# A change to a kernel

A Trainium2 kernel in Tile. Each change is traced through the code before it is run; then its result is given, and at the end why.

## The inputs

From the reference program:

~~~python
D_MODEL = 1024
BATCH = 1
SEQ = 256
DEPTH = 2
D_MIX = D_MODEL
SB_HEAD_DIM = 64
SB_HEADS = (D_MIX // 2) // SB_HEAD_DIM
SB_WIDTH = SB_HEADS * SB_HEAD_DIM
SB_BLOCK = 128
GLA_HEADS = 4
GLA_DV = (D_MIX // 2) // GLA_HEADS
GLA_DK = GLA_DV // 2
GLA_K_WIDTH = GLA_HEADS * GLA_DK
GLA_V_WIDTH = GLA_HEADS * GLA_DV
GLA_RANK = 16
GLA_GATE_NORM = 16.0
GLA_CHUNK = 64
D_IN_PROJ = 3 * SB_WIDTH + 2 * GLA_K_WIDTH + 2 * GLA_V_WIDTH + GLA_RANK
N_GROUPS = 4
EXPERTS_PER_GROUP = 8
TOP_K_IN_GROUP = 2
D_EXPERT = 256
N_MOD = 6
EPS = 1e-6
MIX_WIDTH = D_MODEL
LRU_WIDTH = MIX_WIDTH // 2
LRU_BLOCKS = 8
LRU_BLOCK_DIM = LRU_WIDTH // LRU_BLOCKS
CONV_WIDTH = 4
LRU_C = 8.0
N_HEADS = 8
HEAD_DIM = (MIX_WIDTH - LRU_WIDTH) // N_HEADS
N_KV = 2
Q_PER_KV = N_HEADS // N_KV
NSA_WIDTH = N_HEADS * HEAD_DIM
KV_WIDTH = N_KV * HEAD_DIM
N_BRANCHES = 3
CMP_BLOCK = 32
CMP_STRIDE = 16
SEL_BLOCK = 64
SEL_TOPN = 16
WINDOW = 512
Q_BLOCK = 128
FORCE_BONUS = 1e4
NEG = -1e30
PEER_HEADS = 8
def setup_inputs(seed=0):
    out = dict(first_inputs(seed))
    for name, value in second_inputs(seed + 1).items():
        if name != "x":
            out[name + "_2"] = value
    return out
def setup_inputs(seed=0):
    import zlib
    import numpy as np
    out = dict(_drawn_inputs(seed))
    spreads = {}
    factors = {'norm_mix': 2.733,
     'b_gk': 2.932,
     'q_gain': 8.0,
     'k_gain': 4.769,
     'gla_gain': 4.872,
     'b_router_grp': 11.707,
     'b_router_exp': 3.533,
     'lru_ba_2': 28.909,
     'lru_bx_2': 8.0,
     'cmp_pos_k_2': 30.392,
     'cmpk_b1_2': 48.414,
     'cmpk_b2_2': 64.0,
     'cmp_pos_v_2': 4.316,
     'cmpv_b1_2': 6.258,
     'cmpv_b2_2': 4.376,
     'gn_lru_g_2': 14.565,
     'gn_nsa_g_2': 15.355}
    for name, (base, spread) in spreads.items():
        noise = np.random.default_rng([zlib.crc32(name.encode()), seed]).standard_normal(out[name].shape)
        drawn = base * np.exp(spread * noise) if base else spread * noise
        out[name] = __import__('jax').numpy.asarray(drawn.astype(out[name].dtype))
    for name, factor in factors.items():
        out[name] = (out[name] * factor).astype(out[name].dtype)
    return out
~~~

## The kernel

This version passes the check below. Parts that the changes do not touch are left out, as marked.

~~~python
# ... lines 1 to 3 stand in the diff
import concourse.bass as bass
import concourse.tile as tile
from concourse import mybir
F32 = mybir.dt.float32
F32R = mybir.dt.float32r
F16 = mybir.dt.float16
BF16 = mybir.dt.bfloat16
I32 = mybir.dt.int32
U32 = mybir.dt.uint32
AF = mybir.ActivationFunctionType
ALU = mybir.AluOpType
PSUM = bass.MemoryType.PSUM
DRAM = bass.MemoryType.DRAM
P, T, D, KT, SL = 128, 256, 1024, 8, 64
BIG = 1.0e30
ALPHA = 4.0 ** 0.25
GATE = 4096.0
RAWM = 10
ON_PE = 3
ADA_PE = 3
NORM_AT = 10
class Blank:
    def __getattr__(s, name):
        return s
    def __call__(s, *a, **k):
        return s
    __getitem__ = __add__ = __radd__ = __gt__ = __call__
    def __enter__(s):
        return s
    def __exit__(s, *a):
        return False
class Order:
    def __init__(s):
        s.items, s.end, s.backs = [], 0, []
    def pop(s, srcs, kind, ahead=None):
        s.items.append((srcs, kind))
# ... lines 40 to 48 stand in the diff
        s.end = len(s.items)
# ... lines 50 to 61 stand in the diff
        assert s.at == s.end
# ... lines 63 to 96 stand in the diff
        if n < 0:
            a, b, c = (q.rearrange("p (k n) -> p k n", k=2)[:, :, :-n] for q in (t, h, l))
        else:
            a, b, c = (q[:, :n] for q in (t, h, l))
        if whole:
            engine.tensor_copy(b, a)
        else:
            nc.scalar.activation(b, a, AF.Copy)
        if engine is None:
# ... lines 106 to 111 stand in the diff
                s.issue(j, engine, whole)
    def pop(s, srcs, kind, ahead=None):
# ... lines 114 to 131 stand in the diff
        s.width, s.wait, s.live, s.part = width, [], [], 0.0
    def add(s, *gens):
        s.wait.extend(gens)
    def tick(s, rate=1.0):
        s.part += rate
        while s.part >= 1.0:
            s.part -= 1.0
            if s.wait and len(s.live) < s.width:
                s.live.append(s.wait.pop(0))
            for g in s.live[::-1]:
                if next(g, s) is s:
                    s.live.remove(g)
    def drain(s):
        while s.wait or s.live:
            s.tick()
        s.part = 0.0
class Fill:
    def __init__(s):
        s.todo, s.over = [], 0.0
    def add(s, cost, f):
        s.todo.append((cost, f))
    def steps(s, n, cost, gen):
        for _ in range(n):
            s.add(cost, lambda: next(gen, None))
    def run(s, us):
        spent = s.over
        while s.todo and spent < us:
            c, f = s.todo.pop(0)
            f()
            spent += c
        s.over = max(spent - us, 0.0) if s.todo else 0.0
        return spent
class Net:
    def __init__(s, tc, A, ctx):
        s.tc, s.nc, s.A, s.ctx = tc, tc.nc, A, ctx
        s.dry = isinstance(tc, Blank)
    def bank(s):
        return s.psum.tile([P, 512], F32, name="bank", tag="bank", bufs=4)
    def pair(s):
        return s.psum.tile([P, 2, 512], F32, name="pair", tag="pair", bufs=2)
    def split(s, src, h, l):
        s.nc.scalar.activation(h, src, AF.Copy)
        s.nc.vector.tensor_tensor(l, src, h.bitcast(F32), op=ALU.subtract)
    def mm3(s, out, lh, ll, rh, rl, start, stop):
        mm = s.nc.tensor.matmul
        return [mm(out, lhsT=lh, rhs=rh, start=start, stop=False, skip_group_check=True),
                mm(out, lhsT=lh, rhs=rl, start=False, stop=False, skip_group_check=True),
                mm(out, lhsT=ll, rhs=rh, start=False, stop=stop, skip_group_check=True)]
    def mm(s, out, lhsT, rhs, start=True, stop=True):
        s.nc.tensor.matmul(out, lhsT=lhsT, rhs=rhs, start=start, stop=stop, skip_group_check=True)
    def rsqrt(s, out, in_, scale, eps_tile):
        s.nc.scalar.activation(out, in_, AF.Ln, bias=eps_tile, scale=scale)
        s.nc.scalar.activation(out, out, AF.Exp, scale=-0.5)
    def open_x(s, src):
        s.xpool = s.tc.alloc_tile_pool(name="xpool", bufs=1, side="right", reuse_waits="tile")
        s.X = s.xpool.tile([P, 2, D], F32, name="X")
        s.nc.gpsimd.dma_start(s.X, src)
    def close_x(s, dst):
        for tt in range(2):
            s.nc.sync.dma_start(dst[:, tt], s.X[:, tt])
        s.xpool.release()
    def table(s, name):
        s.nc.scalar.preload_act_table_set(name)
    def setup(s):
        nc, tc, ctx = s.nc, s.tc, s.ctx
        s.const = ctx.enter_context(tc.tile_pool(name="const", bufs=1))
        s.psum = ctx.enter_context(tc.tile_pool(name="psum", bufs=1, space=PSUM))
        c = s.const
        def mk(shape, name, dt=F32):
            return c.tile(shape, dt, name=name)
        s.ident = mk([P, P], "ident")
        nc.gpsimd.memset(s.ident, 0.0)
        nc.gpsimd.affine_select(s.ident, s.ident, pattern=[[-1, P]], compare_op=ALU.not_equal, fill=1.0,
                                base=0, channel_multiplier=1)
        s.ones = mk([P, P], "ones")
        nc.vector.memset(s.ones, 1.0)
        s.eps6 = mk([P, 1], "eps6")
        nc.vector.memset(s.eps6, 1e-6)
        s.eps6x64 = mk([P, 1], "eps6x64")
        nc.vector.memset(s.eps6x64, 64e-6)
# ... lines 212 to 216 left out
    def chunk_fm(s, src, xh, xl, tick=None):
        acc = s.pair().rearrange("p b (m t) -> p b m t", m=2)
        for i in range(4):
            h, l = s.st.pop(*src(i))
# ... lines 221 to 231 left out
    def chunk_tm(s, src, xh, xl, n=512, tick=None):
        acc = s.pair()
        for i in range(4):
            h, l = s.st.pop(*src(i))
# ... lines 236 to 246 left out
    def setup1(s):
# ... lines 248 to 258 left out
        nc.gpsimd.affine_select(s.negtri, s.negtri, pattern=[[-1, P]], compare_op=ALU.is_ge, fill=0.0,
                                base=0, channel_multiplier=1)
# ... lines 261 to 264 left out
        nc.gpsimd.affine_select(s.causal, s.causal, pattern=[[1, P]], compare_op=ALU.is_gt, fill=0.0,
                                base=0, channel_multiplier=-1)
        s.sbbias = mk([P, 384], "sbbias")
        nc.gpsimd.memset(s.sbbias, 0.0)
        for o in (0, 256):
            nc.gpsimd.affine_select(s.sbbias[:, o:o + P], s.sbbias[:, o:o + P], pattern=[[1, P]],
                                    compare_op=ALU.is_gt, fill=-BIG, base=0, channel_multiplier=-1)
# ... lines 272 to 276 left out
        nc.gpsimd.affine_select(s.gmask, s.blk, pattern=[[1, P]], compare_op=ALU.is_ge, fill=0.0,
                                base=0, channel_multiplier=-1)
# ... lines 279 to 286 left out
        s.adas, s.reduces, s.modulated, s.updated = Side(1), Side(1), set(), set()
# ... lines 288 to 293 left out
    def w_ada(s, l, j, k):
        return [(lambda t: t, s.A["w_ada"][l, k * P:(k + 1) * P, j * D:(j + 1) * D])], "plain"
# ... lines 296 to 313 left out
    def ada_pe(s, l, j, n):
# ... lines 315 to 318 left out
        for k in range(n):
            t = s.st.pop(*s.w_ada(l, j, k))
# ... lines 321 to 325 left out
    def ada(s, l, j):
# ... lines 327 to 329 left out
        for k in range(first, KT):
            t = s.st.pop(*s.w_ada(l, j, k))
# ... lines 332 to 339 left out
        if j == 5:
            while l not in s.updated:
                yield
        s.reduces.add(s.ada_reduce(l, j, acc))
    def ada_start(s):
        nc = s.nc
        b = s.pair()
        accs = [s.c1.tile([P, D], F32, name="adaacc", tag="adaacc", bufs=2) for _ in range(2)]
        seen = set()
# ... lines 349 to 352 left out
        tiles = [(0, k) for k in range(8)] + [(1, k) for k in range(ON_PE, 8)]
        for k in range(ON_PE):
            tiles.insert(3 * k + 1, (1, k))
        for i, (j, k) in enumerate(tiles):
            t = s.st.pop(*s.w_ada(0, j, k))
# ... lines 358 to 380 left out
    def ada_reduce(s, l, j, acc):
        nc = s.nc
        for _ in range(2):
# ... lines 384 to 398 left out
    def modulate(s, *need):
        while not s.modulated >= set(need):
# ... lines 401 to 414 left out
    def transposes(s, xs):
        banks = [s.bank().rearrange("p (k t q) -> p k t q", k=2, t=2) for _ in range(4)]
# ... lines 417 to 425 left out
    def mixer1(s, l):
        nc, tc = s.nc, s.tc
        s.st.on_pool = 6
        with tc.tile_pool(name=f"mix1_{l}", bufs=1, reuse_waits="tile") as ph:
# ... lines 430 to 438 left out
            if l == 0:
                start = s.ada_start()
                next(start)
                banks = s.transposes(s.normed(ph))
                next(start)
                s.st.prepare(2, nc.gpsimd)
                next(start)
# ... lines 446 to 468 left out
            done = set()
# ... lines 470 to 476 left out
            heads.add(s.qk_norm(mk, chunk(s.chunk_fm, 1), s.col1(l, "k_gain"), s.eps6, 1.0 / 64, k, done))
            acc = chunk(s.chunk_tm, 2)
            nc.scalar.activation(v, acc, AF.Copy)
            heads.add(*(s.sb_head(sbt, h, q, k, v, oh, ol, done) for h in range(8)))
# ... lines 481 to 483 left out
            h16, l16 = (w[:, :128].rearrange("p (k n) -> p k n", k=8) for w in s.st.pop(*s.w_lr(l)))
# ... lines 485 to 503 left out
            heads.add(*(s.gla_head(mk, l, h, state, gq, gv, gr, oh, ol, done) for h in range(4)))
            acc = [s.pair(), s.pair()]
            for i in range(6):
                need = {2 * i, 2 * i + 1} if i < 4 else {4 + i}
                while not need <= done:
# ... lines 509 to 517 left out
            room = iter([four[:, i] for i in range(4)])
            then = s.gated_update(acc, s.gate, lambda: next(room))
            s.out_last("w_out", l, acc, oh, ol, then)
            next(then)
            s.updated.add(l)
    def qk_norm(s, mk, acc, gain, eps, scale, o, done=None):
# ... lines 524 to 534 left out
        if done is not None:
            done.add("k")
        yield
    def sb_head(s, sbt, h, q, k, v, oh, ol, done):
        nc = s.nc
        while "k" not in done:
# ... lines 541 to 545 left out
        e = next(sbt[0])
# ... lines 547 to 549 left out
        sp = next(sbt[1])
# ... lines 551 to 556 left out
        w = next(sbt[0])
# ... lines 558 to 565 left out
        done.add(h)
# ... lines 567 to 605 left out
    def gla_head(s, mk, l, h, state, gq, gv, gr, oh, ol, done):
# ... lines 607 to 642 left out
        done.add(8 + h)
        yield
    def out_step(s, name, l, k, acc, oh, ol):
        w = s.st.pop(*s.w_rows(name, l, k))
# ... lines 647 to 652 left out
    def out_last(s, name, l, acc, oh, ol, then=None):
        ws = [s.st.pop(*s.w_rows(name, l, k), ahead=a) for k, a in ((6, None), (7, 1))]
        s.in_parts(lambda tt, n: [q for k in (6, 7) for q in s.out_mm(k, ws[k - 6], tt, n, acc, oh, ol)], then)
    def in_parts(s, products, then):
        for tt in range(2):
            for n in range(2):
                mms = products(tt, n)
                if then is None:
# ... lines 661 to 664 left out
                read = next(then)
# ... lines 666 to 673 left out
    def setup_moe(s):
# ... lines 675 to 679 left out
        nc.gpsimd.iota(s.iota, pattern=[[1, 512]], base=0, channel_multiplier=0,
                       allow_small_or_imprecise_dtypes=True)
        s.pidx = mk([P, 1], "pidx")
        nc.gpsimd.iota(s.pidx, pattern=[[0, 1]], base=0, channel_multiplier=1,
                       allow_small_or_imprecise_dtypes=True)
        s.before = mk([P, P], "before", BF16)
# ... lines 686 to 698 left out
        s.halves, s.slot = mk([P, SL], "halves"), mk([P, 32], "slot")
        nc.gpsimd.tensor_tensor(s.halves, s.ident[:, 0:SL], s.ident[:, SL:P], op=ALU.add)
        nc.gpsimd.iota(s.slot, pattern=[[SL, 32]], base=0, channel_multiplier=1, allow_small_or_imprecise_dtypes=True)
        nc.gpsimd.iota(s.slot[SL:], pattern=[[SL, 32]], base=0, channel_multiplier=1,
# ... lines 703 to 745 left out
    def moe(s, l):
        nc, tc = s.nc, s.tc
        with tc.tile_pool(name=f"rawm_{l}", bufs=RAWM, reuse_waits="tile") as pr, \
                tc.tile_pool(name=f"moe_{l}", bufs=1, reuse_waits="tile") as pk:
            s.st.lend(pr, RAWM)
            def mkk(shape, name, dt=F32, bufs=1):
                return pk.tile(shape, dt, name=name, tag=name, bufs=bufs)
            with tc.tile_pool(name=f"moea_{l}", bufs=1, reuse_waits="tile") as pa:
                p = s.moe_plan(l, pa, mkk)
            with tc.tile_pool(name=f"moeb_{l}", bufs=1, reuse_waits="tile") as pb:
# ... lines 756 to 761 left out
    def moe_plan(s, l, ph, mkk):
# ... lines 763 to 779 left out
        def parts(tt):
# ... lines 781 to 794 left out
        parts(0)
        parts(1)
        s.st.prepare(4 + ADA_PE, nc.gpsimd)
# ... lines 798 to 802 left out
        more = s.ada_pe(l, 5, ADA_PE)
        next(more)
# ... lines 805 to 808 left out
        m, less, at = mk([P, 2, 32], "m", BF16), mk([P, 2, 32], "less", BF16), mk([P, 2, 2, 32], "at")
# ... lines 810 to 819 left out
        next(more)
        next(more)
        pos = mkk([P, 2, 2], "pos")
        nc.vector.tensor_tensor(at, oh, pb[:, 0:2, None, :].to_broadcast([P, 2, 2, 32]), op=ALU.mult)
        nc.vector.tensor_reduce(pos, at, axis=mybir.AxisListType.X, op=ALU.add)
# ... lines 825 to 862 left out
        next(weights)
        s.table("silu_and_others")
        for _ in sorted_half(0):
            pass
        rest = sorted_half(1)
        next(rest)
        gu = s.bank()
        s.gate_up(gu, hsel, 0, s.expert_weights(l, 0, 1))
        for _ in rest:
            pass
        second = s.pick(l, 1, hs, offi, mkk)
        s.gate_up(gu, hsel, 1, s.expert_weights(l, 0))
        next(weights)
        rank, ok, key = mkk([P, 2, 2], "rank"), mkk([P, 2, 2], "ok"), mkk([P, 2, 2], "key")
        nc.vector.tensor_tensor(at, oh, oc[:, 0, None, None, :].to_broadcast([P, 2, 2, 32]), op=ALU.mult)
        nc.vector.tensor_reduce(rank, at, axis=mybir.AxisListType.X, op=ALU.add)
# ... lines 879 to 881 left out
        e.tensor_scalar(key, ei, float(SL), 1.0, op0=ALU.mult, op1=ALU.add)
        e.tensor_tensor(key, key, rank, op=ALU.add)
        e.tensor_tensor(key, key, ok, op=ALU.mult)
        e.tensor_scalar(key, key, -1.0, None, op0=ALU.add)
# ... lines 886 to 895 left out
        return dict(wt=wt, rank=rank, key=key, ow=oh, oc=oc, offi=offi, hs=hs, gu=gu, hsel=second, more=more, late=late)
    def expert_weights(s, l, e, ahead=None):
        return lambda half, n: s.st.pop(*s.w_expert(("w_gate", "w_up")[n], l, e, half), ahead=ahead)
# ... lines 899 to 915 left out
    def gate_up(s, gu, hsel, half, w):
        for name in range(2):
            parts = [q.rearrange("p (k n) -> p k n", k=4) for q in w(half, name)]
            for kk in range(4):
                k = half * 4 + kk
                for i, q in enumerate(parts):
# ... lines 922 to 933 left out
    def expert_down(s, h, w, y):
        for k in range(2):
            parts = w(k)
            for n in range(2):
                for i, q in enumerate(parts):
# ... lines 939 to 946 left out
    def moe_experts(s, l, ph, mkk, p):
# ... lines 948 to 950 left out
        def weights_of_slots():
            ws, keys = mk([P, 32], "ws"), mk([P, 2, T], "keys")
            first, diag = mk([P, 4, P], "first"), mk([P, 512], "gs", bufs=2).rearrange("p (i n) -> p i n", i=4)
            for i in range(4):
# ... lines 955 to 958 left out
                nc.vector.tensor_scalar(diag[:, i], s.ident, p["key"][:, tt, c:c + 1], None, op0=ALU.mult)
# ... lines 960 to 970 left out
        def back(e):
            t, n = mk([P, T], "hot1"), s.slot[:, e:e + 1]
# ... lines 973 to 977 left out
        def add(e, tt, n):
            d = slice(n * 512, n * 512 + 512)
            mm = nc.tensor.matmul
            return [mm(acc[tt][:, n], lhsT=m[:, tt * 128:tt * 128 + 128], rhs=q[:, d], start=(e == 0 and i == 0),
                       stop=(e == 31 and i == 1), skip_group_check=True) for i, q in enumerate(y)]
        acc = [s.pair(), s.pair()]
        def down(e):
            def w(k):
                return s.st.pop(*s.w_expert_down(l, e, k))
# ... lines 987 to 1002 left out
        s.st.on_pool = 3
        for e in range(34):
# ... lines 1005 to 1013 left out
            if e == 2:
                ws, keys = next(slots)
                hot = back(0)
                next(hot)
# ... lines 1018 to 1021 left out
            if e == 1:
                slots = weights_of_slots()
                next(slots)
                next(p["more"])
            if e == 3:
                p["posi"], p["most"] = p["late"]()
            if e >= 2:
                m, y = next(hot), weighed(e - 2, yb)
# ... lines 1030 to 1032 left out
            if 2 <= e <= 32:
                hot = back(e - 1)
                next(hot)
# ... lines 1036 to 1044 left out
        next(then)
    def overflow(s, l, p, mkk):
# ... lines 1047 to 1049 left out
        with tc.tile_pool(name=f"over_{l}", bufs=1, reuse_waits="tile") as po:
            def mk(shape, name, dt=F32, bufs=1):
                return po.tile(shape, dt, name="o_" + name, tag="o_" + name, bufs=1)
            rows, more = mk([SL, 3, 32], "rows", I32), mk([P, 3, 32], "more", I32)
            for w in range(3):
                s.slot_rows(oc, SL * (w + 1), rows[:, w], mk)
                nc.vector.tensor_scalar(more[:, w], oc[:, 1], float(SL * (w + 1)), None, op0=ALU.is_gt)
# ... lines 1057 to 1064 left out
            def part(view, src):
                t = mk([P, 1024], "raw")
# ... lines 1067 to 1070 left out
            for w in range(3):
                with tc.For_i(0, 32) as e:
                    need = nc.values_load(more[0:1, w, bass.ds(e, 1)], min_val=0, max_val=1)
                    with tc.If(need > 0):
                        s.more_slots(l, w, e, offi, rows, hs, mk, mkk, part, engines, (wg, wu, wd))
            for tt in range(2):
                for c in range(2):
                    y = mk([P, 1024], "raw")
# ... lines 1079 to 1112 left out
    def setup2(s):
# ... lines 1114 to 1119 left out
        def late():
            s.pidx = mk([P, 1], "pidx2")
            nc.gpsimd.iota(s.pidx, pattern=[[0, 1]], base=0, channel_multiplier=1,
                           allow_small_or_imprecise_dtypes=True)
            s.iota = mk([P, P], "iota2")
            nc.gpsimd.iota(s.iota, pattern=[[1, P]], base=0, channel_multiplier=0,
# ... lines 1126 to 1129 left out
            yield from s.lru_consts(mk)
# ... lines 1131 to 1155 left out
    def attention_consts(s, mk):
# ... lines 1157 to 1159 left out
        nc.gpsimd.iota(nd[:, 0:128], pattern=[[1, 128]], base=0, channel_multiplier=-1,
                       allow_small_or_imprecise_dtypes=True)
        nc.gpsimd.iota(nd[:, 128:384], pattern=[[1, 256]], base=-128, channel_multiplier=-1,
# ... lines 1163 to 1169 left out
        nc.gpsimd.affine_select(s.bias[:, :, 0:128], s.bias[:, :, 0:128], pattern=[[0, 8], [-1, 128]],
                                compare_op=ALU.is_ge, fill=BIG, base=0, channel_multiplier=1)
        nc.gpsimd.affine_select(s.bias[:, :, 128:384], s.bias[:, :, 128:384], pattern=[[0, 8], [-1, 256]],
                                compare_op=ALU.is_ge, fill=BIG, base=128, channel_multiplier=1)
# ... lines 1174 to 1176 left out
        for tt in range(2):
            nc.gpsimd.iota(cd[:, tt], pattern=[[16, 16]], base=31 - 128 * tt, channel_multiplier=-1,
# ... lines 1179 to 1184 left out
        for tt in range(2):
            nc.gpsimd.affine_select(s.cbias[:, tt], s.cbias[:, tt], pattern=[[0, 4], [0, 2], [-16, 16]],
                                    compare_op=ALU.is_ge, fill=BIG, base=128 * tt - 31, channel_multiplier=1)
        s.cvalid = mk([P, 2], "cvalid")
        nc.gpsimd.memset(s.cvalid, 1.0)
        nc.gpsimd.affine_select(s.cvalid[:, 0:1], s.cvalid[:, 0:1], pattern=[[0, 1]], compare_op=ALU.is_ge,
                                fill=0.0, base=-31, channel_multiplier=1)
# ... lines 1192 to 1194 left out
        nc.gpsimd.affine_select(hm, hm, pattern=[[-32, 4], [-16, 2]], compare_op=ALU.is_ge, fill=0.0, base=0,
                                channel_multiplier=1)
        nc.gpsimd.affine_select(hm, hm, pattern=[[32, 4], [16, 2]], compare_op=ALU.is_ge, fill=0.0, base=15,
                                channel_multiplier=-1)
        yield
    def split_t(s, xs, mk, pool):
        nc = s.nc
        xh, xl = mk([P, 8, T], "xth", F32R), mk([P, 8, T], "xtl", F32R)
        def evac(kp, b):
            k = slice(2 * kp, 2 * kp + 2)
            if s.pend is None:
# ... lines 1206 to 1219 left out
    def affine_rows(s, name, l, rows):
        for k, q in enumerate("gb"):
            s.nc.sync.dma_start(rows[:, k], s.A[f"{name}_{q}_2"][l:l + 1, :].to_broadcast([P, D]))
            yield
    def affine_x(s, mk):
        if s.pend is None:
            return
        rows = mk([P, 2, D], "rows")
        yield from s.affine_rows(*s.pend, rows)
# ... lines 1229 to 1233 left out
    def mixer2(s, l, late=None):
        nc, tc = s.nc, s.tc
        s.st.on_pool = 2
        with tc.tile_pool(name=f"mix2_{l}", bufs=1, reuse_waits="tile") as ph:
# ... lines 1238 to 1243 left out
            lru, nsa, cmp, pre, done, st = Side(1), Side(4), Side(1), Side(2), set(), {}
            cmp.add(w["load"]())
# ... lines 1246 to 1260 left out
            lru.add(s.lru(l, mk, xb, w, oh, ol, done, st))
# ... lines 1262 to 1300 left out
            while "lru" not in done:
# ... lines 1302 to 1305 left out
            while nsa.wait or nsa.live:
# ... lines 1307 to 1309 left out
            next(last)
            s.out_step("w_out2", l, 3, acc, oh, ol)
            next(last)
# ... lines 1313 to 1317 left out
            s.st.prepare(2, nc.gpsimd, True)
            s.pend = "ln1", l
    def mixer2_weights(s, l, mk):
# ... lines 1321 to 1328 left out
        def load():
            for _ in range(3):
                yield
            ld(r["kp"][:, :, 2, 0:16], A["cmp_pos"][l])
            for m in (slice(0, 8), slice(8, 16)):
                ld(r["w1"][:, m], A["cmp_w1"][l][:, m])
                yield
            for j, n in enumerate("kv"):
                ld(r["w2"][j * 64:j * 64 + 64], A[f"cmp{n}_w2_2"][l])
            ld(r["brow"], A["b_row2"][l:l + 1, :].to_broadcast([P, 280]))
            ld(r["b2v"], A["cmpv_b2_2"][l:l + 1, :].to_broadcast([P, 64]))
            yield
            for t, name in zip(r["gates"], ("lru_wa_2", "lru_wx_2")):
                v = A[name][l].rearrange("(i two) d e -> two d i e", two=2)
                for o in range(2):
                    ld(t[o * 64:o * 64 + 64, :, o * 64:o * 64 + 64], v[o])
                yield
        r["load"] = load
        return r
    def residual_norm(s, acc, name, l, mk, rows=None):
# ... lines 1349 to 1354 left out
        def add(tt, n):
            read = nc.vector.scalar_tensor_tensor(x(tt, n), x(tt, n), ALPHA, acc[tt][:, n], op0=ALU.mult, op1=ALU.add,
                                                  accum_out=sums[tt][:, n:n + 1])
            if n == 0:
                nc.vector.tensor_scalar(m0[tt], sums[tt][:, 0:1], -2.0 / D, None, op0=ALU.mult)
            return read
# ... lines 1361 to 1368 left out
        def gain(tt):
            if rows is not None:
# ... lines 1371 to 1377 left out
        def apply(tt):
            if rows is not None:
# ... lines 1380 to 1420 left out
    def norm_t(s, l, y, oh, ol, mk):
# ... lines 1422 to 1429 left out
        b = [s.bank().rearrange("p (k t) -> p k t", k=2) for _ in range(2)]
# ... lines 1431 to 1440 left out
    def lru(s, l, mk, xb, w, oh, ol, done, st):
# ... lines 1442 to 1452 left out
        while not s.known:
            yield
        for o, wt, name in ((r, w["gates"][0], "ba"), (ig, w["gates"][1], "bx")):
# ... lines 1456 to 1463 left out
            if o is r:
# ... lines 1465 to 1487 left out
        while "gl" not in st:
            yield
        nc.vector.tensor_tensor(r, r, st["gl"], op=ALU.mult)
        yield from s.group_norm(l, r, oh, ol, mk)
        done.add("lru")
# ... lines 1493 to 1536 left out
    def compressed(s, mk, q, y, st):
# ... lines 1538 to 1554 left out
        while "gv" not in st:
# ... lines 1556 to 1575 left out
    def attend(s, mk, i, g, q, kk, y, st):
        nc = s.nc
        r, h = slice(g * 64, g * 64 + 64), g * 4 + i
        parts = (slice(0, 128), slice(128, 384))
        nm, sm = mk([P, 2, 2], "nm", bufs=4), mk([P, 2, 2], "sm", bufs=4)
        p = mk([P, 2, 384], "p", bufs=4)
        for tt in range(2):
# ... lines 1583 to 1585 left out
            for br in range(2):
                nc.vector.tensor_tensor_reduce(p[:, br, parts[tt]], z[:, br], s.bias[:, h, parts[tt]], 1.0, 3.0e38,
                                               ALU.add, ALU.min, nm[:, br, tt:tt + 1])
        for br in range(2):
            for tt in range(2):
                nc.scalar.activation(p[:, br, parts[tt]], p[:, br, parts[tt]], AF.Exp, bias=nm[:, br, tt:tt + 1],
# ... lines 1592 to 1594 left out
        for br in range(2):
# ... lines 1596 to 1600 left out
            pts.append(pt)
        yield
        while "vt" not in st:
# ... lines 1604 to 1620 left out
    def peer(s, l):
        nc, tc, A = s.nc, s.tc, s.A
        s.st.on_pool = 2
        with tc.tile_pool(name=f"peer_{l}", bufs=1, reuse_waits="tile") as pk:
            def mkk(shape, name, dt=F32, bufs=1):
                return pk.tile(shape, dt, name=name, tag=name, bufs=bufs)
            with tc.tile_pool(name=f"peert_{l}", bufs=1, reuse_waits="tile") as pt:
# ... lines 1628 to 1631 left out
            def up(e):
                h, w = s.st.pop(*s.w_u(l, e))
# ... lines 1634 to 1640 left out
            with tc.tile_pool(name=f"peera_{l}", bufs=1, reuse_waits="tile") as pa:
                fill = Fill()
                choice = s.peer_choice(l, pa, xh, xl, (eb[:, 0], eb[:, 1], gT), fill)
                next(choice)
                s.table("gelu_apprx_tanh_and_others")
                more = True
                while more or fill.todo:
                    if not more:
                        s.st.on_pool = 0
                    nc.scalar.activation(G[:, e], up(e), AF.Gelu_apprx_tanh)
                    e += 1
                    more = next(choice, 0) is None
                    fill.run(s.PEER_FILL[0 if more else 1])
            with tc.tile_pool(name=f"peerg_{l}", bufs=1, reuse_waits="tile") as pg:
# ... lines 1655 to 1658 left out
                while known < T or z is not None:
                    i += 1
                    if z is not None:
# ... lines 1662 to 1668 left out
                    late = gates.pop(0) if known < T and i > 1 else None
# ... lines 1670 to 1672 left out
                    if i < T // 4:
                        gates.append(s.peer_gates(pg, eb, gh, G, 4 * i))
                        next(gates[-1])
                    z = up(e) if e < P else None
                    if 0 < i <= T // 4:
                        next(gates[0])
                    if late:
                        next(late, None)
            with tc.tile_pool(name=f"peerw_{l}", bufs=1, reuse_waits="tile") as pw:
# ... lines 1682 to 1693 left out
                room = [mkk([P, 8, T], q, F32R).bitcast(F32).rearrange("p k t -> p (k t)")
                        .rearrange("p (k n) -> p k n", k=2) for q in ("xth", "xtl")]
                part, affine = weigh(0), Side(1)
                affine.add(s.affine_x(lambda *_: room[0]))
                if l == 1:
                    affine.add(s.affine_rows("ln2", l, room[1]))
                for e in range(P - 2):
                    w = s.st.pop(*s.w_rows("peer_v_2", l, e))
# ... lines 1702 to 1708 left out
                norm = s.residual_norm(acc, "ln2", l, mk, room[1] if l == 1 else None)
                ws = [(e, p, s.st.pop(*s.w_rows("peer_v_2", l, e), ahead=1))
                      for e, p in ((P - 2, part), (P - 1, weigh(P - 1)))]
                s.in_parts(lambda tt, n: [q for e, p, w in ws for q in down(e, p, w, tt, n)], norm)
                s.st.prepare(2, nc.gpsimd, True)
# ... lines 1714 to 1716 left out
    def top16(s, jobs):
        nc = s.nc
        for x, _, v, i in jobs:
# ... lines 1720 to 1732 left out
    def peer_choice(s, l, ph, xh, xl, dst, fill):
# ... lines 1734 to 1739 left out
        def scores(c, acc):
            qts = []
            for m2 in range(2):
                qt = mk([P, 2, T], "qt", bufs=2)
                nc.scalar.activation(qt, acc[:, 2 * m2:2 * m2 + 2], AF.Copy)
                qts.append(qt)
            yield
            for m2 in range(2):
# ... lines 1748 to 1753 left out
                def job(m2=m2, sc=sc):
                    j = c * 4 + m2 * 2
                    tmp = [mk([P, 256], "tmp16", bufs=2).rearrange("p (m n) -> p m n", m=2) for _ in range(2)]
                    yield from s.top16([(sc[:, tt, m], tmp[tt][:, m], val[:, tt, j + m], idx[:, tt, j + m])
# ... lines 1758 to 1773 left out
    def peer_tail(s, tt, mk, val, idx, dst, fill):
# ... lines 1775 to 1778 left out
        def cands(h0):
            cand, jobs = mk([P, 2, 16, 16], "sc", bufs=3), []
            for j in range(2):
# ... lines 1782 to 1784 left out
                jobs.append((cand[:, j].rearrange("p a b -> p (a b)"), mk([P, 256], "tmp16", bufs=2),
                             cv[:, h], ci[:, h]))
            yield
            yield from s.top16(jobs)
# ... lines 1789 to 1813 left out
        def found(half, h0):
            nc.vector.tensor_reduce(ex[half][:, h0:h0 + 2], state.pop((half, h0)), axis=mybir.AxisListType.X,
# ... lines 1816 to 1854 left out
def lay1(I):
# ... lines 1856 to 1858 left out
    for l in range(2):
# ... lines 1860 to 1862 left out
        parts = [col(I["norm_mix"][l]), col(I["norm_ffn"][l]), col(b[0]), col(b[1]), col(b[3]), col(b[4]),
                 col(I["b_gk"][l]), np.concatenate([I["q_gain"][l]] * 2)[:, None],
                 np.concatenate([I["k_gain"][l]] * 2)[:, None], I["gla_gain"][l][:, None]]
        cols.append(np.concatenate(parts, axis=1))
# ... lines 1867 to 1869 left out
def lay2(I):
# ... lines 1871 to 1873 left out
    for l in range(2):
# ... lines 1875 to 1878 left out
        rows.append(np.concatenate([b[1920:2048], b[2176:2328]]))
        x = I["w_in_2"][l]
        w.append(np.concatenate([x[:, :1024], x[:, 1024:1536][:, QPERM], x[:, 1536:1920], x[:, 2048:2176],
                                 x[:, 1920:2048], x[:, 2176:2328]], axis=1))
        cw = np.concatenate([col(I["conv_w_2"][l, j]) for j in range(4)], axis=1)
        parts = [col(fm), cw, col(I["conv_b_2"][l]), col(I["lru_ba_2"][l]), col(I["lru_bx_2"][l]),
# ... lines 1885 to 1887 left out
        parts += [col(I[n][l]) for n in ("ln1_g_2", "ln1_b_2", "ln2_g_2", "ln2_b_2")]
        cols.append(np.concatenate(parts, axis=1))
        pos.append(np.stack([I[n][l].reshape(16, P).T for n in ("cmp_pos_k_2", "cmp_pos_v_2")], axis=1))
        w1.append(np.stack([I[n][l].reshape(16, P, 64).transpose(1, 0, 2) for n in ("cmpk_w1_2", "cmpv_w1_2")], axis=2))
# ... lines 1892 to 1902 left out
def body(tc, A, out, order=None):
    with ExitStack() as ctx:
# ... lines 1905 to 1907 left out
        raw = ctx.enter_context(tc.tile_pool(name="raw", bufs=3))
        parts = ctx.enter_context(tc.tile_pool(name="parts", bufs=3))
        n.st = Order() if order is None else Stream(n, order, raw, 3, parts, 3, 2)
        ctx.enter_context(tc.manual_schedule())
        with tc.tile_pool(name="c1", bufs=1) as n.c1, tc.tile_pool(name="raw1", bufs=RAW1) as raw, \
                tc.tile_pool(name="parts1", bufs=PARTS1) as parts:
            n.st.widen(raw, RAW1, parts, PARTS1, 4)
# ... lines 1915 to 1920 left out
        with tc.tile_pool(name="c2", bufs=1) as n.c2:
# ... lines 1922 to 1931 left out
def kernel(**inputs):
    from concourse import bacc
    from concourse.bass_utils import run_bass_kernel_spmd
    I = {k: np.asarray(v) for k, v in inputs.items()}
# ... lines 1936 to 1943 left out
    order = body(Blank(), A, out)
# ... lines 1945 to 1948 left out
~~~

## The check

Each version is built for the chip and then run in the instruction-level simulator with its race detector on. The run must end, and the outputs must be finite and agree with the reference within bounds. A version can fail by a data race, a semaphore race, a deadlock, NaN or inf, wrong values, a read of memory that it has not written, or a refusal by the build. The simulator fills memory that was never written with NaN and refuses most reads of bytes that still belong to an earlier tile. Tile gives a tile its slot at its first write; tiles of one tag take their slots in the order in which the code first writes them, while other ready work may be reordered; a deadlock over slots is found when the kernel is built.

## Change 1, to the kernel above

~~~diff
--- before.py
+++ after.py
@@ -1,3 +1,4 @@
+from collections import deque
 from contextlib import ExitStack
 from itertools import cycle
 import numpy as np
@@ -40,9 +41,7 @@
         return Blank() if kind == "plain" else (Blank(), Blank())
     def widen(s, *pools):
         pass
-    prepare = lend = hold = keep = widen
-    def take(s, pool):
-        return Blank()
+    prepare = lend = widen
     def give_back(s):
         s.backs.append(len(s.items))
     def narrow(s, ahead):
@@ -50,12 +49,13 @@
 class Stream:
     def __init__(s, net, order, raw, nraw, parts, nparts, ahead):
         s.net, s.todo, s.end, s.backs = net, order.items, order.end, order.backs
-        s.free, s.used, s.kept = [(raw, len(s.todo))] * nraw, {}, (None, 0)
+        s.rooms, s.done = [(raw, nraw, len(s.todo), deque())], set()
         s.parts, s.base, s.more = [parts] * nparts, nparts, False
-        s.ahead, s.on_pool, s.stop = ahead, 0, len(s.todo)
+        s.ahead, s.on_pool = ahead, 0
         s.loaded, s.ready, s.at, s.next, s.count = {}, {}, 0, 0, 0
+        s.held = []
     def widen(s, raw, nraw, parts, nparts, ahead):
-        s.free += [(raw, s.end)] * nraw
+        s.rooms.insert(0, (raw, nraw, s.end, deque()))
         s.parts = s.parts + [parts] * nparts
         s.more, s.ahead = True, ahead
     def narrow(s, ahead):
@@ -63,34 +63,36 @@
         s.parts = s.parts[:s.base]
         s.more, s.ahead = False, ahead
     def lend(s, raw, n):
-        s.free += [(raw, s.backs[0])] * n
-    def keep(s, pool, n):
-        s.kept = pool, n
-        for q in s.free[:]:
-            if q[0] is pool and s.kept[1]:
-                s.free.remove(q)
-                s.kept = pool, s.kept[1] - 1
-    def take(s, pool):
-        assert s.kept == (pool, 0)
-        return pool.tile([P, 1024], F32, name="raw", tag="raw")
+        s.rooms.insert(0, (raw, n, s.backs[0], deque()))
     def give_back(s):
         assert s.at == s.backs.pop(0)
-    def hold(s, on):
-        s.stop = s.backs[0] if on else len(s.todo)
-    def load(s, i):
-        slot = min((q for q in s.free if q[1] > i), key=lambda q: q[1], default=None)
-        if slot is None:
+    def load(s):
+        i = s.next
+        for pool, n, end, held in s.rooms:
+            if i < end and (len(held) < n or held[0] in s.done):
+                break
+        else:
             return False
-        s.free.remove(slot)
-        s.used[i] = slot
-        t = slot[0].tile([P, 1024], F32, name="raw", tag="raw")
+        if len(held) == n:
+            held.popleft()
+        held.append(i)
+        t = pool.tile([P, 1024], F32, name="raw", tag="raw")
         for view, src in s.todo[i][0]:
             s.net.nc.sync.dma_start(view(t), src)
         s.loaded[i] = t
+        s.next += 1
         return True
+    def loads(s):
+        while s.next < len(s.todo) and s.load():
+            pass
+    def splits(s, i):
+        return s.parts[s.count % (len(s.parts) if s.more and i < s.end else s.base)]
+    def room(s, i):
+        return sum(p is s.splits(i) for _, p in s.held) < s.parts.count(s.splits(i))
     def issue(s, i, engine=None, whole=False):
         nc, t, n = s.net.nc, s.loaded.pop(i), s.todo[i][1]
-        p = s.parts[s.count % (len(s.parts) if s.more and i < s.end else s.base)]
+        p = s.splits(i)
+        s.held.append((i, p))
         h = p.tile([P, 1024], F32R, name="wh", tag="wh")
         l = p.tile([P, 1024], F32R, name="wl", tag="wl")
         s.count += 1
@@ -106,6 +108,7 @@
             engine = nc.gpsimd if s.on_pool and s.count % s.on_pool == 0 else nc.vector
         engine.tensor_tensor(c, a, b.bitcast(F32), op=ALU.subtract)
         s.ready[i] = (h, l)
+        s.done.add(i)
     def prepare(s, n, engine, whole=False):
         for j in range(s.at, min(s.next, s.at + n)):
             if j in s.loaded and s.todo[j][1] != "plain":
@@ -114,18 +117,15 @@
         i = s.at
         s.at += 1
         if i:
-            q = s.used.pop(i - 1)
-            if q[0] is s.kept[0] and s.kept[1]:
-                s.kept = q[0], s.kept[1] - 1
-            else:
-                s.free.append(q)
-        while s.next < s.stop and s.load(s.next):
-            s.next += 1
+            s.done.add(i - 1)
+        s.held = [q for q in s.held if q[0] >= i]
+        s.loads()
         if kind == "plain":
             return s.loaded.pop(i)
         for j in range(i, min(s.next, i + (s.ahead if ahead is None else ahead) + 1)):
-            if j in s.loaded and s.todo[j][1] != "plain":
+            if j in s.loaded and s.todo[j][1] != "plain" and s.room(j):
                 s.issue(j)
+        s.loads()
         return s.ready.pop(i)
 class Side:
     def __init__(s, width):
~~~

### Trace

1. The diff in order.
   - It imports `deque`.
   - `Order` loses `hold`, `keep` and `take`; `prepare = lend = widen` stays.
   - `Stream.__init__` swaps `free/used/kept` for `rooms` of (pool, n, end, deque) and adds `done` and `held`; `stop` goes.
   - `widen` and `lend` insert a room at the front.
   - `load` picks a room by FIFO head; tag `raw` is unchanged.
   - `loads`, `splits` and `room` are new.
   - `issue` records `(i, p)` in `held` and adds `i` to `done` after the subtract.
   - `pop` marks `i-1` done, trims `held`, loads, splits only if `s.room(j)`, then loads again.
   - No shape, PSUM bank, hand-written semaphore or pool size changes.

2. Names. Could any printed caller still use what was removed? Printed callers are `pop`, `prepare`, `lend` and `widen`. `overflow` takes its raw tiles by `mk([P, 1024], "raw")` from its own pool `po`, not by `take`. Calls to `narrow` and `give_back` are in left-out lines, and both methods remain. Whether a left-out line calls `hold`, `keep` or `take` cannot be seen; the diff changes no such line. `deque` is imported before use, and the `for ... else` in `load` returns False only when no room breaks the loop.

3. Is a raw buffer reused before its reads are in the program? For a split item, `issue` writes `b` from `a`, then `engine.tensor_tensor(c, a, b.bitcast(F32), op=ALU.subtract)` reads `a` again, and only then comes `s.done.add(i)`. The consumer receives `(h, l)`, never `t`. Every raw reader is thus traced before the next tile of that slot gets its DMA, and Tile puts the wait on those reads. The earlier reuse is ordered.

4. Plain items. `pop` returns `s.loaded.pop(i)` and does not mark `i`; `s.done.add(i - 1)` comes in the following pop. That is the moment at which the old code appended the slot to `free`. In `ada_pe` and `ada`, `t` is taken once per pop; the lines reading it are left out. The lifetime is not shortened.

5. First trips, base room only, n=3, ahead 2, all items split.
   - Pop 0: `loads` fills 0, 1, 2, with held=[0,1,2], `next`=3. Item 3 finds head 0 not done and stops.
   - The split loop covers j=0,1,2, parts count 0, 1, 2 of 3, each with room. All three become done.
   - The second `loads` then loads 3, 4, 5, each after `popleft` of a done head, `next`=6; item 6 finds head 3 not done.
   - Pop 1: `held` is trimmed to [1,2]; j=1,2 are ready, and j=3 sees 2 < 3 and is split. Head 3 is done, so item 6 loads.
   - A middle pop i holds parts i, i+1, i+2 and raw i+3, i+4, i+5. Three parts slots suffice, and three raw slots hold only unsplit items.

6. Can FIFO heads differ from the order in which Tile frees slots? A pool with n slots receives its tiles in item order. A head that is plain and unread blocks the room even when a later split item is done. That only delays a load; a slot is never claimed while its head is live.

7. Can `s.loaded.pop(i)` or the split of i find nothing loaded? If `next == i` at pop i, every index below i is done, as each pop adds its predecessor. The base room has end `len(s.todo)`, so its head is done or there is space, and i loads.

8. Can `s.room(j)` refuse j == i, so that `s.ready.pop(i)` raises KeyError? `held` keeps only entries >= i. For i to be refused, later items would have to fill its pool while i was unsplit.
   - Splits and `prepare` both run upward from `s.at`.
   - A refusal does not advance `count`, so the next j of the same kind is refused as well.
   - At `end`, j >= end selects the base pool instead. While wide, successive splits take consecutive places of the cycle; a refusal arises when the pool that `count` selects already has its whole share in `held`. If refusals were in the widened pool, only items >= end in the base pool could pass, up to the base pool's three. The unsplit i < end still maps by `count` modulo the wide length, and once it is at the head the entries below it are trimmed. To be blocked it would need base entries from >= end filling all three while i itself maps to base. With a head-of-window ahead of 4 and `prepare` reaching 7 items including plain ones, this needs `PARTS1` to be small; its value is not printed. Under consecutive splitting with three base slots plus `PARTS1`, a window of five fits for any `PARTS1` of two or more.

9. `held` is trimmed too early in `out_last`: pops k=6 and k=7 come before the matmuls of 6. Could a parts slot be claimed while 6 is unread? Pop 7 uses ahead=1, so at most 6, 7, 8 are live: three base slots. The item 9 that would be the fourth is outside the range. The peer ending uses ahead=1 on both pops: P-2, P-1 and one more, again three. `prepare(2, nc.gpsimd, True)` is traced after `in_parts`, so the slots of P-2 and P-1 have their readers by then.

10. `prepare` bypasses `room`. In `moe_plan`, `prepare(4 + ADA_PE, ...)` covers seven items, three of them plain, four splits, in the wide phase. The new `next` may be further ahead than before, but the range is still capped at `s.at + n`. The splits counted are the same as those that fit before.

11. Room end tests. `lend` uses `s.backs[0]`, `widen` uses `s.end`; both reject i >= end, so a closed pool is never asked for a tile. With front insertion the lent pool is tried first, then the wide, then the base, the same preference as the old minimum end while `backs[0]` lies below `s.end`. The second lend reads the next `backs` value after `give_back` popped the first.

12. Does the earlier load block the sync queue for ever? An added DMA waits on a split traced before it; that split waits on matmuls of items popped before, whose inputs are also traced before. Every edge points backward in the traced order, so other sync DMAs behind it, such as `affine_rows`, are only delayed. Each DMA's completion is awaited through Tile's semaphores. The Trainium skill, "DMA: Bandwidth & Descriptors", says two DMAs on a queue are not ordered in their writes, but two loads into one slot here are separated by the earlier tile's readers, which themselves waited for the first load.

13. Weighing. The arithmetic is untouched: same sources, same splits, only engines and moments may shift with `count`. The riskiest new access is the DMA of item i+3 into the slot of an item split but not yet popped; it is closed by `s.done.add(i)` standing after the final read of `t`. The remaining exposure is the unprinted callers and the pool change at `end`, neither of which yields a fault in the printed lines. The forecast is that the version passes.

Verdict before the run: it passes the check (chance of passing: 83 in 100).

### Result

The version passed the check.

## Why change 1 passed

A near version deadlocked:

~~~text
DeadlockException: Deadlock detected!
Tile wh_12091 (needed by I-12093, InstActivation from kernel.py::100) is waiting for a slot of tag 'wh' (without tag= or offset=, a tile's tag is its name) of pool 'parts' (bufs=3); all of that tag's slots are held by wh_12030, wh_12040, wh_12081.
Tile raw_12095 (needed by I-12096, InstDMACopy from kernel.py::80) is waiting for a slot of tag 'raw' (without tag= or offset=, a tile's tag is its name) of pool 'raw' (bufs=3); all of that tag's slots are held by raw_12034, raw_12044, raw_12085.
If the tiles on a line above must be live at the same time, raise bufs= for their tag or give some of them another tag.
[cut]
~~~

From that version to this one:

~~~diff
--- before.py
+++ after.py
@@ -54,4 +54,5 @@
         s.ahead, s.on_pool = ahead, 0
         s.loaded, s.ready, s.at, s.next, s.count = {}, {}, 0, 0, 0
+        s.held = []
     def widen(s, raw, nraw, parts, nparts, ahead):
         s.rooms.insert(0, (raw, nraw, s.end, deque()))
@@ -85,7 +86,12 @@
         while s.next < len(s.todo) and s.load():
             pass
+    def splits(s, i):
+        return s.parts[s.count % (len(s.parts) if s.more and i < s.end else s.base)]
+    def room(s, i):
+        return sum(p is s.splits(i) for _, p in s.held) < s.parts.count(s.splits(i))
     def issue(s, i, engine=None, whole=False):
         nc, t, n = s.net.nc, s.loaded.pop(i), s.todo[i][1]
-        p = s.parts[s.count % (len(s.parts) if s.more and i < s.end else s.base)]
+        p = s.splits(i)
+        s.held.append((i, p))
         h = p.tile([P, 1024], F32R, name="wh", tag="wh")
         l = p.tile([P, 1024], F32R, name="wl", tag="wl")
@@ -113,9 +119,10 @@
         if i:
             s.done.add(i - 1)
+        s.held = [q for q in s.held if q[0] >= i]
         s.loads()
         if kind == "plain":
             return s.loaded.pop(i)
         for j in range(i, min(s.next, i + (s.ahead if ahead is None else ahead) + 1)):
-            if j in s.loaded and s.todo[j][1] != "plain":
+            if j in s.loaded and s.todo[j][1] != "plain" and s.room(j):
                 s.issue(j)
         s.loads()
~~~

The easiest place to break is a split made ahead. `issue` takes a `wh`/`wl` slot in program order. If that slot is held by an item whose matmuls are traced only after a later pop, the split waits on code behind itself.

Items at or past `s.end` may use only the base pool, `parts`, with three slots, yet while `s.ahead` is 4 the window covers five items. A pop just before `s.end` can therefore want four base splits. In the code before the change, a base raw slot returned only at the next pop, so at most three such items were loaded. Now `s.done.add(i)` in `issue` frees the raw slot at the split, so loading runs further and that cap is gone.

The near version split regardless. Its message shows `wh_12091` waiting on `parts` (bufs=3), held by `wh_12030`, `wh_12040` and `wh_12081`. `raw_12095` waits too, likely because the blocked split must first read the raw tile in its slot. That this is the `s.end` boundary is likely; the message names no item.

The passing version records each split in `s.held`, and in `pop` drops entries below `i` and splits only under `and s.room(j)`. The rule, from the code and message: unconsumed splits in a pool must not exceed its slots when their matmuls wait on code behind the next split.

On a chip. No chip run of this version is shown, and a pass in the simulator leaves that open.

The trace in hindsight. The forecast was right. Steps 3, 5 and 12 carry it: raw reuse follows the last read, and three live splits fit three base slots. Step 8 treats `room` only as a danger and never says that early raw release removed the old cap, so the real risk is only partly closed. Its last sentence, that a window of five fits for any `PARTS1` of two or more, does not hold just before `s.end`, where four of the five items may use only the three base slots and `room` must refuse one.

Step 9's bound, "at most 6, 7, 8 are live", holds in mixer1 for another reason. The pop for k=6 has `ahead=None`, hence `s.ahead`, which is 4 after `widen`: the window covers five items, 6 to 10, but 8 to 10 are plain `w_ada` items and are not split.

Steps 2, 4, 8 and 10 rested on left-out lines or on the value of `PARTS1`. The pass settles for this build that no needed method is missing, no head item is refused, and `prepare` does not overfill.

To carry over. When a prefetcher starts freeing its source slots earlier, check whether those slots had also been limiting how many downstream tiles were live, and count unconsumed tiles per destination pool at the boundary where the choice of pools narrows.
